# A change to a kernel

A Trainium2 kernel in raw Bass. Each change is traced through the code before it is run; then its result is given, and at the end why.

## The inputs

From the reference program:

~~~python
D_MODEL = 2048
BATCH = 1
SEQ = 256
DEPTH = 1
CHUNK = 64
HEAD_DIM = 128
SWA_Q_HEADS = 8
SWA_KV_HEADS = 2
WINDOW = 128
WINDOW_CHUNKS = WINDOW // CHUNK
SB_HEADS = 8
SB_BLOCK = 128
DN_HEADS = 8
DN_CONV = 4
SWA_Q_W = SWA_Q_HEADS * HEAD_DIM
SWA_KV_W = SWA_KV_HEADS * HEAD_DIM
SB_W = SB_HEADS * HEAD_DIM
DN_W = DN_HEADS * HEAD_DIM
IN_WIDTHS = (SWA_Q_W, SWA_KV_W, SWA_KV_W,
             SB_W, SB_W, SB_W,
             3 * DN_W, DN_HEADS, DN_HEADS, DN_W,
             D_MODEL, D_MODEL, D_MODEL)
N_IN = sum(IN_WIDTHS)
N_GROUPS = 4
EXPERTS_PER_GROUP = 8
N_EXPERTS = N_GROUPS * EXPERTS_PER_GROUP
TOP_K = 2
D_EXPERT = 512
MOE_BLOCK = 128
PLE_DIM = 256
kernel_name = "hybrid_swa_stickbreak_gdn_hiermoe"
~~~

The reference program's inputs, by name, type and shape:

~~~text
x: float32 [1, 256, 2048]
p: float32 [1, 1, 256, 256]
mix_norm: float32 [1, 2048]
w_in: float32 [1, 2048, 14864]
swa_q_norm: float32 [1, 128]
swa_k_norm: float32 [1, 128]
swa_sinks: float32 [1, 8]
sb_q_norm: float32 [1, 128]
sb_k_norm: float32 [1, 128]
dn_conv: float32 [1, 4, 3072]
dn_a_log: float32 [1, 8]
dn_dt_bias: float32 [1, 8]
dn_out_norm: float32 [1, 128]
w_branch_a: float32 [1, 1024, 2048]
w_branch_b: float32 [1, 1024, 2048]
w_branch_c: float32 [1, 1024, 2048]
w_out: float32 [1, 2048, 2048]
ffn_norm: float32 [1, 2048]
w_group: float32 [1, 2048, 4]
b_group: float32 [1, 4]
w_router: float32 [1, 2048, 32]
b_router: float32 [1, 32]
w_e_gate: float32 [1, 32, 2048, 512]
w_e_up: float32 [1, 32, 2048, 512]
w_e_down: float32 [1, 32, 512, 2048]
ple_norm: float32 [1, 2048]
w_ple_gate: float32 [1, 2048, 2048]
w_ple_proj: float32 [1, 256, 2048]
~~~

## The kernel

This version passes the check below. Parts that the changes do not touch are left out, as marked.

~~~python
import concourse.bass as bass
from concourse import mybir
from contextlib import ExitStack
F32 = mybir.dt.float32
F32R = mybir.dt.float32r
I32 = mybir.dt.int32
ALU = mybir.AluOpType
ACT = mybir.ActivationFunctionType
AX = mybir.AxisListType
ds = bass.ds
P = 128
D = 2048
KT = D // P
S = 256
TT = S // P
CH = 64
NCH = S // CH
NH = 8
SWQ, SWK, SWV = 0, 1024, 1280
SBQ, SBK, SBV = 1536, 2560, 3584
DNQ, DNK, DNV, DNAB, DNZ = 4608, 5632, 6656, 7680, 7696
GATE = 8720
N_IN = GATE + 3 * D
NE, NG, EPG = 32, 4, 8
DE = 512
WIN = 32
NSLOT = 2 * S
PLE = 256
HS = P ** -0.5
EPS = 1e-6
BIG = 1e30
F_NGC, F_BETA, F_BEG, F_KD, F_SINK, F_CONV = 0, 2, 4, 6, 8, 9
NF = 21
SMALL, LATE = 11, 9
EXP_LN_SET = 6
PAIRS, PRO = 4, 4
NG_U, NU = 72, 88
def gate_units(i):
    return range(4) if i == 0 else range(6 * i - 2, 6 * i + 2)
def branch_units(i):
    return range(6 * i + 8, 6 * i + 10) if i < 11 else range(70, 72)
def out_units(n):
    return range(NG_U + 4 * n, NG_U + 4 * n + 4)
FIRST = 17
TRANSPOSE_AT = (26, 44, 62, 73)
# ... lines 46 to 52 stand in the diff
    ctx = ExitStack()
    with ctx:
        def sb(name, shape, dt=F32):
            return ctx.enter_context(nc.sbuf_tensor(name, shape, dt))
        sems = {}
        base = {name: (group, i) for group, names in (
            ("pool_step", ("ab_zero", "iota", "ident", "consts")),
            ("pe_step", ("ksw_ss", "rows_bc", "abT", "vT", "ab_tok", "gc", "lT_mm", "logits", "pT_mm", "counts", "places", "slots")),
            ("act_step", ("x_squares0", "x_rms0", "x_squares1", "x_rms", "x_n1", "ksw_sq", "ksw_rt", "v_raw", "abT_sb", "vt_sw", "ab_sp", "gc_exp", "x1_rms", "gexps")),
            ("dve_step", ("eps", "x_bias0", "x_n0", "x_bias1", "w_hi0", "rb", "kT_sw", "ab_v", "g", "gc_sb", "maxes", "chosen", "pT", "windows",
                          "jobs"))) for i, name in enumerate(names)}
        base.update(x3T_in=("xnT_in", 8), late_in=("x_in0", 16), x_in=("x_half0", 16), wpp_in=("x_half1", 16))
        for b in range(PAIRS):
            base[f"ufull{b}"] = (f"full{b}", 16 * (1 + 2 * NH))
        base["u_hi"], base["u_lo"] = ("w_hi", PRO + 8 * NH), ("v_lo", 4 * NH + 2)
        for b in PL_PIECE:
            base[f"plfull{b}"] = (f"mfull{b}", 16 * (NE // 2 if b < 2 else NE))
        def sem(name):
            name = base.get(name, (name, 0))[0]
            if name not in sems:
                sems[name] = ctx.enter_context(nc.semaphore(name))
            return sems[name]
        def event(name, n):
            name, before = base.get(name, (name, 0))
            return sem(name), n + before
        ring_at = -(-nc.sbuf_base // 32) * 32
        ring = sb("ring", [P, 24576])
        x_tok_at = -(-nc.sbuf_base // 32) * 32
        x_tok = sb("x_tok", [P, TT, D])
# ... lines 82 to 105 left out
        za, sp = tmp(384), tmp(384)
# ... lines 107 to 131 left out
        rs2 = sb("rs2", [P, 8])
# ... lines 133 to 141 left out
        dn_hi, dn_lo = (nc.alloc_sbuf_tensor_at(name, [P, 512], F32R, offset=places[of])
                        for name, of in (("dn_hi", "r_dn"), ("dn_lo", "sq_dn")))
# ... lines 144 to 166 left out
        pple = mo[:, 0:4096].rearrange("p (t n) -> p t n", t=TT)
# ... lines 168 to 179 left out
        plh = [nc.alloc_sbuf_tensor_at(f"plh{i}", [P, 8, 512], F32R, offset=o) for i, o in enumerate((hp_at, ring_at + 16384 * 2))]
        pll = [nc.alloc_sbuf_tensor_at(f"pll{i}", [P, 8, 512], F32R, offset=ring_at + 16384 * PL_PIECE[i]) for i in range(4)]
# ... lines 182 to 195 left out
        NPL = 8
        pl_slot = [ring[:, 4096 * i:4096 * i + 4096].rearrange("p (t n) -> p t n", t=8) for i in PL_PIECE]
        pe_e = [mo[:, 8192 + 512 * i:8704 + 512 * i] for i in range(2)]
        dump3 = ring[:, 20480:22528]
        wpp = pple
        bank = [ctx.enter_context(nc.psum_tensor(f"bank{i}", [P, 512], F32)) for i in range(8)]
        BLOCKS = (slice(0, CH), slice(CH, P))
# ... lines 203 to 214 left out
        wpg_v = w_ple_gate.rearrange("a (t p) n -> p (a t) n", p=P)
        wpp_v = w_ple_proj.rearrange("a (t p) n -> p (a t) n", p=P)
        out_v = out.rearrange("a (t p) n -> p (a t) n", p=P)
# ... lines 218 to 222 left out
        def _(sp):
            for t in range(TT):
                for name, c in (("x_in", 0), ("x_half", D // 2)):
                    sp.dma_start(x_tok[:, t, c:c + D // 2], x.rearrange("a (t p) n -> p (a t) n", p=P)[:, t, c:c + D // 2])\
                      .then_inc(sem(f"{name}{t}"), 16)
            sp.dma_start(ng[:], mix_norm.rearrange("a (t p) -> p (a t)", p=P)).then_inc(sem("ng_in"), 16)
            for s, c in enumerate((SWK, SWK + P, SWV, SWV + P)):
# ... lines 230 to 245 left out
            for i, (to, of) in enumerate(small):
                sp.dma_start(to, of).then_inc(sem("small_in"), 16)
            assert len(small) == SMALL and len(convs + late) == LATE
            for s in range(8):
                for to, of in (convs if s == 2 else late if s == 4 else []):
                    sp.dma_start(to, of).then_inc(sem("late_in"), 16)
# ... lines 252 to 258 left out
            def unit_load(u):
# ... lines 260 to 263 left out
                if u >= NG_U:
                    n, k = (u - NG_U) // 4, 4 * ((u - NG_U) % 4)
                    of = w_out_v[:, k:k + 4, 512 * n:512 * n + 512]
                else:
                    for i in range(12):
                        n, b = i // 3, i % 3
                        if u in gate_units(i):
                            k = 4 * (u - gate_units(i)[0])
                            of = w_in_v[:, k:k + 4, GATE + b * D + 512 * n:GATE + b * D + 512 * n + 512]
                        if u in branch_units(i):
                            k = 4 * (u - branch_units(i)[0])
                            of = w_br_v[b][:, k:k + 4, 512 * n:512 * n + 512]
                sp.dma_start(unit_slot[u % PAIRS], of).then_inc(sem(f"ufull{u % PAIRS}"), 16)
# ... lines 277 to 286 left out
            for u in range(NU):
# ... lines 288 to 290 left out
                if u == 74:
# ... lines 292 to 295 left out
                    sp.dma_start(x_tok[:], x.rearrange("a (t p) n -> p (a t) n", p=P)).then_inc(sem("x_in"), 16)
# ... lines 297 to 311 left out
            def later_pieces(h, odd, skip_up=False):
                e = 2 * h + odd
                first = isinstance(h, int) and h == 0
                if not first:
                    before = blocks_before(e - 1)
                    for i in range(3):
                        if skip_up and i == 2:
                            continue
                        sp.wait_ge(*event(f"mused{i}", before))
                        expert_piece(i, e, odd).then_inc(sem(f"mfull{i + 6 * odd}"), 16)
                before = blocks_before(e)
                if first:
                    sp.wait_ge(*event("mused2", before))
                    expert_piece(2, e + 1).then_inc(sem("mfull2"), 16)
                for i in range(3, 6):
                    sp.wait_ge(*event(f"mused{i}" if i < 5 else "y_mm", before))
                    expert_piece(i, e).then_inc(sem(f"mfull{i}"), 16)
            later_pieces(0, 1)
            later_pieces(1, 0, True)
            later_pieces(1, 1)
            with sp.Fori(2, NE // 2) as h:
                for odd in range(2):
                    later_pieces(h, odd)
            before = blocks_before(NE - 1)
            blocks = before + sp.value_load(jobs[0:1, 0, NE - 1:NE], min_val=0, max_val=7) + 1
            for u in range(NPL):
                if u < 4:
                    sp.wait_ge(*event(f"mused{PL_PIECE[u]}", before if u < 2 else blocks))
# ... lines 340 to 352 stand in the diff
            pool.iota(ioi, pattern=[[1, NSLOT + WIN]], base=0, channel_multiplier=0)
            pool.memset(r_dn, 0.0).then_inc(sem("ab_zero"), 1)
            pool.memset(ident[:], 0.0)
            pool.memset(ones[:], 1.0)
            pool.memset(nones[:], -1.0)
            pool.memset(capsb[:], 0.0)
            pool.memset(capdn, 0.0)
            pool.memset(masksw[:], 0.0)
            pool.memset(row_cols, 0.0)
            pool.drain()
            pool.tensor_copy(iota[:], ioi).then_inc(sem("iota"), 1)
            sel_(out=ident[:], in_=ident[:], compare_op=ALU.not_equal, fill=1.0, base=0, pattern=[[-1, P]],
                 channel_multiplier=1).then_inc(sem("ident"), 1)
            sel_(out=negL[:], in_=nones[:], compare_op=ALU.is_ge, fill=0.0, base=0, pattern=[[-1, P]], channel_multiplier=1)
            sel_(out=upper[:], in_=ones[:], compare_op=ALU.is_gt, fill=0.0, base=0, pattern=[[1, P]], channel_multiplier=-1)
            for b in (0, 2):
                sel_(out=capsb[:, b, :], in_=capsb[:, b, :], compare_op=ALU.is_gt, fill=-BIG, base=0,
                     pattern=[[1, P]], channel_multiplier=-1)
            sel_(out=capdn, in_=capdn, compare_op=ALU.is_ge, fill=-BIG, base=0, pattern=[[1, P]], channel_multiplier=-1)
            sel_(out=nmask, in_=nones[:], compare_op=ALU.is_gt, fill=0.0, base=0, pattern=[[1, P]], channel_multiplier=-1)
            sel_(out=cumc, in_=ones[:], compare_op=ALU.is_ge, fill=0.0, base=0, pattern=[[1, P]], channel_multiplier=-1)
            sel_(out=sufc, in_=ones[:], compare_op=ALU.is_gt, fill=0.0, base=0, pattern=[[-1, P]], channel_multiplier=1)
            pool.drain()
            pool.memset(masksw[CH:P, 1, CH:P], -BIG)
            pool.drain()
            pool.memset(masksw[0:CH, 0, CH:P], -BIG)
            pool.memset(masksw[0:CH, 2, CH:P], -BIG)
            pool.drain()
            pool.memset(masksw[:, 1, 0:CH], -BIG)
            pool.tensor_scalar(desc[:, 0:NG], iota[:, 0:NG], -1.0, float(NG), ALU.mult, ALU.add)
            pool.tensor_scalar(desc[:, NG:NG + NE], iota[:, 0:NE], -1.0, float(NE), ALU.mult, ALU.add)
            pool.tensor_scalar(thr[:], iota[0:NE, 0:8], float(WIN), float(WIN), ALU.mult, ALU.add)
# ... lines 385 to 411 left out
        def _(pe):
# ... lines 413 to 425 left out
            def tile(to, p, t, lo, part=0, parts=1, hold=None):
                steps = [(w_, x_, k) for w_, x_ in ((wh[p], xh), (wh[p], xl), (wl[p], xh)) for k in range(KT)]
# ... lines 428 to 430 left out
                for i in range(part * n, part * n + n):
                    w_, x_, k = steps[i]
# ... lines 433 to 436 left out
                    m = mm(to, w_[:, k, :], x_[:, k, :], start=(i == 0), stop=(i == len(steps) - 1))
                return m
            def key_pass(g, w_, x_, part, ready=()):
                for k in range(KT):
# ... lines 441 to 443 left out
                    m = mm(bank[0][:, g * S:g * S + S], w_[:, k, :], x_[:, k, :], start=(g + part + k == 0),
                           stop=(part == 2 and k == KT - 1), skip_group_check=True)
# ... lines 446 to 463 left out
            for k0 in range(0, KT, 4):
                for i, x_ in enumerate(x_parts):
                    for j in range(4):
                        m = mm(bank[7][32 * j:32 * j + 32, 0:S], abw[:, k0 + j, :], x_[:, k0 + j, :], start=(k0 + i == 0),
# ... lines 468 to 474 left out
            def wide(h, q, hold=None):
# ... lines 476 to 481 left out
                for i in range(*PIECES[q % 4]):
# ... lines 483 to 486 left out
                    if i < KT:
                        m = mm(to[:].rearrange("p (a n) -> p a n", a=2), wh[p][:, i, :], xhl[:, :, i, :], start=(i == 0), stop=False,
                               skip_group_check=True)
                    else:
                        m = mm(to[:, 0:S], wl[p][:, i - KT, :], xh[:, i - KT, :], start=False, stop=(i == 2 * KT - 1),
                               skip_group_check=True)
                if q % 4 == 3:
                    m.then_inc(sem("tile_mm"), 1)
            def mix(m, n, dense):
# ... lines 496 to 515 left out
                mm(bank[3][:, 0:S], kk[:, 0:P], qk_sb[:, 0:S], start=True, stop=False, skip_group_check=True)
                mm(bank[3][:, S:S + P], kk[:, P:S], qk_sb[:, P:S], start=False, stop=False, skip_group_check=True)\
# ... lines 518 to 539 left out
                mm(bank[3][:, 0:S], negL[:], sp[:, 0:S], start=False, stop=False, skip_group_check=True)
                mm(bank[3][:, P:S], nones[:], sp[:, S:S + P], start=False, stop=False, skip_group_check=True)
                mm(bank[3][:, S:S + P], negL[:], sp[:, S:S + P], start=False, stop=True, skip_group_check=True)\
# ... lines 543 to 553 left out
                for r in range(6):
                    dense(13 + r, lambda: (pe.wait_ge(*event("dn_round", 6 * n - 5 + r)),
                                           pe.wait_ge(*event("dn_roundp", 6 * n - 5 + r))))
                    for t in range(TT):
                        for i, rows_ in enumerate(BLOCKS):
                            if r < 5:
                                w_ = powT[rows_, t, 0, :] if r else nT[rows_, t, CH * i:CH * i + CH]
                                mm(pm_psum[BLOCKS[1 - i], t, :], w_, pm[rows_, t, :], start=True, stop=True)
                        for i, rows_ in enumerate(BLOCKS):
# ... lines 563 to 565 left out
                            elif r < 5:
# ... lines 567 to 570 left out
                    if r == 0:
                        pe.wait_ge(*event("sw_pT", n))
                        pe.wait_ge(*event("sb_v", n))
                        mm(bank[2][:, 0:S], v_sw[:, 0:P], pT[:, 0:S], start=True, stop=False, skip_group_check=True)
                        mm(bank[2][:, P:S], v_sw[:, P:S], pT[:, S:3 * P], start=False, stop=True, skip_group_check=True)\
                            .then_inc(sem("sw_av"), 1)
                    if r == 1:
                        pe.wait_ge(*event("sb_a", n))
                        pe.wait_ge(*event("sw_out", n))
                        mm(bank[2][:, S:2 * S], v_sb[:, 0, :], am[:, 0:S], start=True, stop=False, skip_group_check=True)
                        mm(bank[2][:, S + P:2 * S], v_sb[:, 1, :], am[:, S:3 * P], start=False, stop=True,
                           skip_group_check=True).then_inc(sem("sb_av"), 1)
# ... lines 583 to 631 left out
            def row_products(of):
                for g in range(4):
                    m = mm(bank[3 + g][:], ones[32 * g:32 * g + 32, :], of[32 * g:32 * g + 32, 0:512], start=True, stop=True)
# ... lines 635 to 652 left out
            def unit(u, to, hi, lo, k0, first, last, a=0, b=24, hold=None):
                p = u % PAIRS
                steps = [(x_, w_, t, k) for x_, w_ in ((hi, uh), (lo, uh), (hi, ul)) for t in range(TT) for k in range(4)]
                if a == 0:
                    pe.wait_ge(*event("u_hi", u + 1))
                for j in range(a, b):
                    x_, w_, t, k = steps[j]
                    if j == 16 and u == 1:
                        pe.wait_ge(*event("w_lo", 4 * NH + 2))
                    elif j == 16:
# ... lines 663 to 665 left out
                    m = mm(to[t][:], x_(k0 + k, t), w_[p][:, k, :], start=(first and j < 8 and k == 0),
                           stop=(last and j >= 16 and k == 3))
                if b == 24:
                    m.then_inc(sem("unit_mm"), 1)
            tok = lambda t: slice(t * P, t * P + P)
# ... lines 671 to 690 left out
            def branch(i):
# ... lines 692 to 694 left out
                elif i >= 1:
# ... lines 696 to 716 left out
            def x1_transposes(n):
                for t in range(TT):
# ... lines 719 to 721 left out
                    for j in range(4):
                        m = pe.transpose(bank[4 + t][:, j * P:j * P + P], x_tok[:, t, (4 * n + j) * P:(4 * n + j) * P + P], ident[:])
# ... lines 724 to 768 left out
            mm(bank[7][:, 0:32], upper[:], O[:, 0, :], start=True, stop=False, skip_group_check=True)
            mm(bank[7][:, 32:64], upper[:], O[:, 1, :], start=False, stop=False, skip_group_check=True)
            mm(bank[7][:, 32:64], ones[:], O[:, 0, :], start=False, stop=False, skip_group_check=True)
            pe.wait_ge(*event("windows", 1))
            for t in range(TT):
                m = mm(bank[7][:, t * 32:t * 32 + 32], cntb, upper[0:NE, 0:NE], start=False, stop=(t == 1),
                       skip_group_check=True)
# ... lines 776 to 786 left out
            def window(v, gate_full, full, odd, first=False):
                at = (2, 3, 0, 1) if first else (0, 1, 2, 3)
# ... lines 789 to 801 left out
                for i, b in ((0, 0), (1, 0), (2, 1), (3, 1)):
# ... lines 803 to 814 left out
                    elif i == 3:
# ... lines 816 to 839 left out
            def expert(h, odd):
                e = 2 * h + odd
                gate_full, full = (h + 1) * 16, (e + 1) * 16
                first = isinstance(h, int) and e == 0
                w0 = 0 if first else pe.value_load(jobs[0:1, 1, ds(e, 1)], min_val=0, max_val=64)
                more = pe.value_load(jobs[0:1, 0, ds(e, 1)], min_val=0, max_val=7)
                with pe.Fori(0, more + 1) as w:
                    window(w0 + w + 1, gate_full, full, odd, first)
            def ple_part(n):
                for t in range(TT):
                    for j in range(2):
                        m = mm(bank[t][:], kT_sw[:, j, t * P:t * P + P], wpp[:, j, ds(n * 512, 512)],
                               start=(j == 0), stop=(j == 1))
                m.then_inc(sem("pple_mm"), 1)
            pe.wait_ge(*event("jobs", 1))
            pe.wait_ge(*event("h_tok", 2))
            pe.wait_ge(*event("wpp_in", 16))
            expert(0, 0)
            expert(0, 1)
            expert(1, 0)
            expert(1, 1)
            with pe.Fori(2, 6) as h:
                for odd in range(2):
                    expert(h, odd)
                ple_part(h - 2)
            with pe.Fori(6, NE // 2) as h:
                for odd in range(2):
                    expert(h, odd)
# ... lines 868 to 908 stand in the diff
            for u in range(2):
                pe.wait_ge(*event("p_lo", u + 1))
                for t in range(TT):
                    m = ple_mm(u, t, 2, last=(u == 1))
                m.then_inc(sem("ple_used"), 1)
            for u in range(2, NPL - 1):
                pe.wait_ge(*event("p_hi", 2 * u + 2))
                for product in range(3):
                    if product == 2:
                        pe.wait_ge(*event("p_lo", u + 1))
                    for t in range(TT):
                        m = ple_mm(u, t, product, first=(u % 2 == 0 and product == 0), last=(u % 2 == 1 and product == 2))
                    if product == 1:
# ... lines 922 to 933 stand in the diff
        def _(act):
            def f(out, in_, func, **kw):
                return act.activation(out, in_, func, **kw)
            def load_exp_ln():
                act.add_instruction(mybir.InstLoadActFuncSet(act_func_set_id=EXP_LN_SET, name=nc.get_next_instruction_name(),
                                                             engine=mybir.EngineType.Activation))
            def inverse_root(to, of, scale):
                f(to, of, ACT.Ln, scale=scale, bias=epsb[:, 0:1])
                act.drain()
                return f(to, to, ACT.Exp, scale=-0.5)
            load_exp_ln()
            act.wait_ge(*event("eps", 1))
            for t in range(TT):
                for i, c in enumerate(range(0, D, D // 2)):
                    act.wait_ge(*event(f"{('x_in', 'x_half')[i]}{t}", 16))
                    f(dump[:, c:c + D // 2], x_tok[:, t, c:c + D // 2], ACT.Square, accum_out=rs2[:, 2 * i + t:2 * i + t + 1])
                    d = act.drain()
                    if i == 0:
                        d.then_inc(sem(f"x_squares{t}"), 1)
                act.wait_ge(*event(f"x_bias{t}", 1))
                f(rs2[:, 4 + t:5 + t], rs2[:, 2 + t:3 + t], ACT.Ln, scale=1.0 / D, bias=rs2[:, 6 + t:7 + t])
                act.drain()
                f(rs2[:, 4 + t:5 + t], rs2[:, 4 + t:5 + t], ACT.Exp, scale=-0.5).then_inc(sem("x_rms" if t else "x_rms0"), 1)
            act.drain()
            f(x_n[:, 1, :], x_tok[:, 1, :], ACT.Copy, scale=rs2[:, 5:6]).then_inc(sem("x_n1"), 1)
            act.drain()
            def hi(h, s):
                p, before = s % PAIRS, 0 if isinstance(h, int) and h < 0 else 1 + 2 * h + s // PAIRS
# ... lines 962 to 991 left out
            f(gt[:, 5, :].rearrange("p (t h) -> p t h", t=TT), ab_psum[:, :, 8:16], ACT.Exp, scale=-1.0)
            act.drain()
            f(gt[:, 1, :], gt[:, 1, :], ACT.Exp, scale=-1.0)
# ... lines 995 to 1005 left out
            def mix(n, evac, hi, sigmoid_conv):
# ... lines 1007 to 1031 left out
                f(za, za, ACT.Exp, scale=-1.0)
# ... lines 1033 to 1038 left out
                f(kbg, bank[6][:, P:S], ACT.Copy, scale=hs[:, F_BEG + 1:F_BEG + 2])
                f(kdec, bank[6][:, 0:P], ACT.Copy, scale=hs[:, F_KD:F_KD + 1])
                for t in range(TT):
                    i = f(vb[:, t * P:t * P + P], bank[6][:, S + t * P:S + t * P + P], ACT.Copy,
                          scale=hs[:, F_BETA + t:F_BETA + t + 1])
# ... lines 1044 to 1059 left out
                for r in range(5):
# ... lines 1061 to 1069 left out
                    if r == 4:
                        f(ez, raw_z, ACT.Sigmoid).then_inc(sem("z_sig"), 1)
# ... lines 1072 to 1081 left out
                f(nwT, bank[7][:, 0:P], ACT.Copy, scale=-1.0).then_inc(sem("dn_nw"), 1)
# ... lines 1083 to 1093 left out
            def conv_sig(n):
                act.wait_ge(*event("dn_conv", n))
                f(ex, cv, ACT.Sigmoid).then_inc(sem("dn_sig"), 1)
# ... lines 1097 to 1108 left out
            def sig(i):
# ... lines 1110 to 1112 left out
                for t in range(TT):
                    f(esig[t], bank[2 * (i % 2) + t][:], ACT.Sigmoid).then_inc(sem("gsig"), 1)
# ... lines 1115 to 1119 left out
            def x1_squares(n):
                for t in range(TT):
                    act.wait_ge(*event("x1", 2 * n + t + 1))
                    f(ysb, x_tok[:, t, n * 512:n * 512 + 512], ACT.Square,
# ... lines 1124 to 1131 left out
            for u in range(11, NU):
                if u % 6 == 1 and 13 <= u <= 73:
                    sig((u - 7) // 6)
                if u - 3 in TRANSPOSE_AT:
                    merged_hi(TRANSPOSE_AT.index(u - 3))
# ... lines 1137 to 1143 left out
            f(lT, bank[6][0:NG + NE, 0:S], ACT.Copy).then_inc(sem("lT"), 1)
            x1_squares(3)
            for t in range(TT):
                f(sm[:, 8 + 4 * t:12 + 4 * t], sm[:, 4 * t:4 * t + 4], ACT.Copy, accum_out=rs2[:, t:t + 1])
            act.drain()
            inverse_root(rs2[:, 4:6], rs2[:, 0:2], 1.0 / D).then_inc(sem("x1_rms"), 1)
            act.drain()
            for t in range(TT):
                f(h_tok[:, t, :, :], x_tok[:, t, :].rearrange("p (c k) -> p k c", k=KT), ACT.Copy,
                  scale=rs2[:, 4 + t:5 + t]).then_inc(sem("h_tok"), 1)
            act.wait_ge(*event("maxes", 1))
            f(rsm[:, 8, :], rsm[:, 7, :], ACT.Exp)
            for t in range(TT):
                f(lg[:, t, 0:NG], lg[:, t, 0:NG], ACT.Exp, bias=rsm[:, 6, t:t + 1], accum_out=rsm[:, 9, t:t + 1])
            act.drain().then_inc(sem("gexps"), 1)
            def window(v):
                act.wait_ge(*event("gate_mm", v))
                f(eg, bank[0][:, 0:P], ACT.Sigmoid).then_inc(sem("gate_sig"), 1)
                act.wait_ge(*event("swT_mm", v))
                f(swT, bank[2][:, 0:S].rearrange("p (t n) -> p t n", t=TT), ACT.Copy).then_inc(sem("swT"), 1)
                act.wait_ge(*event("hT_mm", v))
                f(hT, bank[2][:, S:S + P], ACT.Copy).then_inc(sem("hidT"), 1)
                act.wait_ge(*event("y_mm", v))
                f(ysb, bank[3][:], ACT.Copy).then_inc(sem("y"), 1)
            act.wait_ge(*event("jobs", 1))
            with act.Fori(0, NE) as e:
                more = act.value_load(jobs[0:1, 0, ds(e, 1)], min_val=0, max_val=7)
                w0 = act.value_load(jobs[0:1, 1, ds(e, 1)], min_val=0, max_val=64)
# ... lines 1172 to 1178 stand in the diff
            def ple_hi(q):
# ... lines 1180 to 1187 stand in the diff
                for k in range(4 * half, 4 * half + 4):
# ... lines 1189 to 1206 stand in the diff
                act.drain()
            inverse_root(rs2[:, 4:6], rs2[:, 0:2], 1.0 / D)
            act.drain()
            for q in range(4, 8):
                ple_hi(q)
            for n in range(4):
                for t in range(TT):
# ... lines 1214 to 1220 stand in the diff
        def _(dve):
            tt, ts, stt = dve.tensor_tensor, dve.tensor_scalar, dve.scalar_tensor_tensor
            def nxt():
                dve.drain()
            dve.memset(epsb[:], EPS).then_inc(sem("eps"), 1)
            dve.memset(raw_dn[:, :, 0:3], 0.0)
            dve.wait_ge(*event("ident", 1))
            dve.tensor_tensor(ab_sel[:], ident[:, 0:16], ident[:, 32:48], ALU.add)
            dve.drain()
            dve.tensor_tensor(ab_sel[:], ab_sel[:], ident[:, 64:80], ALU.add)
            dve.drain()
            dve.tensor_tensor(ab_sel[:], ab_sel[:], ident[:, 96:112], ALU.add)
            def x_bias(t):
                dve.wait_ge(*event(f"x_squares{t}", 1))
                ts(rs2[:, 6 + t:7 + t], rs2[:, t:t + 1], 1.0 / D, EPS, ALU.mult, ALU.add).then_inc(sem(f"x_bias{t}"), 1)
            x_bias(0)
            dve.wait_ge(*event("x_rms0", 1))
            ts(x_n[:, 0, :], x_tok[:, 0, :], rs2[:, 4:5], None, ALU.mult).then_inc(sem("x_n0"), 1)
            x_bias(1)
            dve.wait_ge(*event("ng_in", 16))
            for i in range(8):
                t, k = i // 4, 4 * (i % 4)
                dve.wait_ge(*event("xnT_in", i + 1))
                tt(xnT[:, k:k + 4, t * P:t * P + P], bank[2 + i % 4][:].rearrange("p (k n) -> p k n", k=4),
                   bc(ng[:, k:k + 4].unsqueeze(2), [P, 4, P]), ALU.mult).then_inc(sem("xnT"), 1)
            dve.wait_ge(*event("full0", 16))
            dve.tensor_copy(wh[0][:], slot[0]).then_inc(sem("w_hi0"), 1)
            for k in range(0, KT, 4):
# ... lines 1249 to 1272 left out
            tt(g_(0), ab_psum[:, :, 0:8], bc(rb[:, 0:8].unsqueeze(1), [P, TT, 8]), ALU.add).then_inc(sem("ab_v"), 1)
            dve.wait_ge(*event("ab_sp", 1))
            stt(g_(2), g_(0), 0.0, g_(1), ALU.max, ALU.add)
            ts(gt[:, 5, :], gt[:, 5, :], 1.0, None, ALU.add)
# ... lines 1277 to 1290 left out
            def add_halves(s, h):
# ... lines 1292 to 1294 left out
                dve.tensor_reduce(to, bank[s % 2][:].rearrange("p (a n) -> p n a", a=2), AX.X, ALU.add).then_inc(sem("raw"), 1)
# ... lines 1296 to 1318 left out
            def tap(j, n):
# ... lines 1320 to 1323 left out
                for part in range(3):
# ... lines 1325 to 1327 left out
                    else:
                        i = stt(o, raw_dn[:, part, j:j + S], w, o, ALU.mult, ALU.add)
# ... lines 1330 to 1334 left out
            def mix(n, next_tap, next_silu, lo, evac):
# ... lines 1336 to 1348 left out
                for t in range(TT):
                    i = stt(decT[:, t * P:t * P + P], G[:, t * P:t * P + P], hs[:, F_NGC + t:F_NGC + t + 1], capdn,
                            ALU.add, ALU.min)
# ... lines 1352 to 1357 left out
                stt(sp, bank[3][:, 0:384], 0.0, za, ALU.max, ALU.add)
# ... lines 1359 to 1364 left out
                tt(smx, bank[4][:, 0:384], masksw[:].rearrange("p b n -> p (b n)"), ALU.add)
# ... lines 1366 to 1378 left out
                for i, rows_ in enumerate(BLOCKS):
                    tt(powT[rows_, :, 1, :], nT[rows_, :, CH * i:CH * i + CH],
                       bc(ident[rows_, CH * i:CH * i + CH].unsqueeze(1), [CH, TT, CH]), ALU.add)
# ... lines 1382 to 1386 left out
                tt(sm[:, 8:10], sm[:, 4:6], sm[:, 6:8], ALU.add)
# ... lines 1388 to 1394 left out
                for r in range(6):
                    dve.wait_ge(*event("dn_sqr", 6 * n - 5 + r))
                    if r < 5:
                        i = dve.tensor_copy(powT[:, :, 0, :], pow_psum[:, :, 0, :])
                        if r:
                            i = tt(powT[:, :, 1, :], pow_psum[:, :, 1, :], powT[:, :, 1, :], ALU.add)
                        i.then_inc(sem("dn_round"), 1)
                    else:
                        for j, rows_ in enumerate(BLOCKS):
                            i = tt(inv[rows_, :, CH * j:CH * j + CH], pow_psum[rows_, :, 1, :], powT[rows_, :, 1, :], ALU.add)
# ... lines 1405 to 1460 left out
            def prod(i):
# ... lines 1462 to 1469 left out
                for t in range(TT):
                    if b:
                        tt(macc[t], macc[t], esig[t], ALU.add).then_inc(sem("merging"), 1)
# ... lines 1473 to 1479 left out
            def x1_add(n):
                dve.wait_ge(*event("unit_mm", out_units(n)[3] + 1))
                dve.wait_ge(*event("x_in", 16))
                for t in range(TT):
                    o = x_tok[:, t, n * 512:n * 512 + 512]
                    tt(o, o, bank[2 * (n % 2) + t][:], ALU.add).then_inc(sem("x1"), 1)
# ... lines 1486 to 1496 left out
            for u in range(11, NU):
# ... lines 1498 to 1501 left out
                if u - 3 in TRANSPOSE_AT:
                    merged_lo(TRANSPOSE_AT.index(u - 3))
# ... lines 1504 to 1515 left out
            for t in range(TT):
                stt(lg[:, t, :], bank[7][:, 36 * t:36 * t + 36], rs2[:, 4 + t:5 + t], rb[:, 24:60], ALU.mult, ALU.add)
# ... lines 1518 to 1538 left out
            for t in range(TT):
                e4 = el[:, t, :].rearrange("p (g e) -> p g e", g=NG)
                tt(e4, e4, bc(gm[:, t, :].unsqueeze(2), [P, NG, EPG]), ALU.add)
            nxt()
            def first_max(m, first, one_hot, scratch):
# ... lines 1544 to 1549 left out
                dve.tensor_reduce(R(first), scratch, AX.X, ALU.max)
                nxt()
                tt(one_hot, bc(desc[:, NG:].unsqueeze(1), [P, TT, NE]), b8(first, NE), ALU.is_equal)
# ... lines 1553 to 1555 left out
            stt(el, oh1, -3e38, el, ALU.mult, ALU.add)
# ... lines 1557 to 1560 left out
            tt(O, oh1, oh2, ALU.add).then_inc(sem("chosen"), 1)
# ... lines 1562 to 1568 left out
            dve.tensor_reduce(thr[:, 0:1], cmp8[:], AX.X, ALU.add)
            nxt()
            ts(nwb, bc(thr[:, 0:1], [NE, P]), 1.0, None, ALU.add).then_inc(sem("windows"), 1)
            dve.wait_ge(*event("gexps", 1))
            ts(R(10), R(8), 1.0, None, ALU.add)
# ... lines 1574 to 1583 left out
            tt(posw[:, 2:4, :], rt[:, 7], rt[:, 8], ALU.add)
            dve.wait_ge(*event("places", 1))
            pos = bank[7][:, 0:64].rearrange("p (t e) -> p t e", t=TT)
            stt(rt[:, 9], pos, 1.0, O, ALU.add, ALU.mult)
# ... lines 1588 to 1595 left out
            def projected(n):
                dve.wait_ge(*event("pple_mm", n + 1))
                for t in range(TT):
                    dve.tensor_copy(pple[:, t, ds(n * 512, 512)], bank[t][:])
            def add(v, t):
                dve.wait_ge(*event("c_mm", 2 * v - 1 + t))
                for j in range(4):
                    o = x_tok[:, t, j * 512:j * 512 + 512]
                    i = tt(o, o, bank[4 + j][:], ALU.add)
                i.then_inc(sem("x2"), 1)
            def window(v, c):
# ... lines 1607 to 1615 left out
                add(v, 0)
                dve.wait_ge(*event("gate_sig", v))
                tt(eg, eg, bank[0][:, 0:P], ALU.mult)
                for t in range(TT):
                    i = ts(sw[:, t, :].rearrange("p (j s) -> p j s", j=4), bc(iota[:, ds(c, WIN)].unsqueeze(1), [P, 4, WIN]),
                           pw[:, t:t + 1], pw[:, 2 + t:3 + t], ALU.is_equal, ALU.mult)
                i.then_inc(sem("sw"), 1)
                nxt()
                dve.wait_ge(*event("up_mm", v))
                tt(hh, eg, bank[1][:, 0:P], ALU.mult).then_inc(sem("hidden"), 1)
                add(v, 1)
            def expert(e):
                if not isinstance(e, int):
                    w0 = dve.value_load(jobs[0:1, 1, ds(e, 1)], min_val=0, max_val=64)
                    c0 = dve.value_load(jobs[0:1, 2, ds(e, 1)], min_val=0, max_val=NSLOT)
                else:
                    w0 = c0 = 0
                more = dve.value_load(jobs[0:1, 0, ds(e, 1)], min_val=0, max_val=7)
                dve.tensor_copy(pw[:], posw[:, :, ds(e, 1)].rearrange("p a e -> p (a e)"))
                nxt()
                with dve.Fori(0, more + 1) as w:
                    c = nc.s_assert_within(c0 + w * WIN, 0, NSLOT, skip_runtime_bounds_check_because=
                                           "a window starts before its expert's last slot")
                    window(w0 + w + 1, c)
            expert(0)
            with dve.Fori(1, 4) as e:
                expert(e)
            with dve.Fori(2, 6) as h:
                expert(2 * h)
                expert(2 * h + 1)
                projected(h - 2)
# ... lines 1647 to 1660 stand in the diff
                for k in range(8):
                    if k % 4 == 0:
                        dve.wait_ge(*event("p_hi", 2 * u + k // 4 + 1))
                    i = stt(pll[u % 4][:, k, :], pl_slot[u % 4][:, k, :], ngp[:, 8 * (u % 2) + k:8 * (u % 2) + k + 1],
                            plh[u % 2][:, k, :], ALU.mult, ALU.subtract)
                i.then_inc(sem("p_lo"), 1)
            for i in range(6):
                chunk_add(i)
            chunk_lo(0)
# ... lines 1670 to 1684 stand in the diff
                result(n)
                for u in (2 * n + 4, 2 * n + 5):
                    if u < NPL:
                        ple_lo(u)
_INS = ["x", "p", "mix_norm", "w_in", "swa_q_norm", "swa_k_norm", "swa_sinks", "sb_q_norm", "sb_k_norm", "dn_conv",
        "dn_a_log", "dn_dt_bias", "dn_out_norm", "w_branch_a", "w_branch_b", "w_branch_c", "w_out", "ffn_norm",
        "w_group", "b_group", "w_router", "b_router", "w_e_gate", "w_e_up", "w_e_down", "ple_norm", "w_ple_gate",
        "w_ple_proj"]
def kernel(**inputs):
    import numpy as _np
    import concourse.bacc as _bacc
    from concourse.bass_utils import run_bass_kernel_spmd as _run
    nc = _bacc.Bacc("TRN2", target_bir_lowering=False, num_devices=1, dynamic_dma_scratch_size=512)
    arrays, args = {}, []
    for name in _INS:
        a = _np.ascontiguousarray(inputs[name])
        arrays[f"in_{name}"] = a
        args.append(nc.dram_tensor(f"in_{name}", a.shape, mybir.dt.from_np(a.dtype), kind="ExternalInput").ap())
    args.append(nc.dram_tensor("out_0", (1, S, D), F32, kind="ExternalOutput").ap())
    hybrid_trunk(nc, *args)
    r = _run(nc, [arrays], core_ids=[0])
    return r.results[0]["out_0"]
~~~

## The check

Each version is built for the chip and then run in the instruction-level simulator with its race detector on. The run must end, and the outputs must be finite and agree with the reference within bounds. A version can fail by a data race, a semaphore race, a deadlock, NaN or inf, wrong values, a read of memory that it has not written, or a refusal by the build. The simulator fills memory that was never written with NaN and refuses most reads of bytes that still belong to an earlier tile.

## Change 1, to the kernel above

~~~diff
--- before.py
+++ after.py
@@ -46,7 +46,8 @@
 PL_PIECE = (0, 1, 3, 4)
 CHUNK_BANK = (0, 1, 2, 3, 4, 5, 0, 1)
 ACC_BANK = (6, 4, 2, 0)
-CHUNK_ORDER = (0, 1, 4, 5, 2, 3, 6, 7)
+CHUNKS = tuple((t, j) for j in range(4) for t in range(TT))
+HALVES = (slice(0, 256), slice(256, 512))
 def hybrid_trunk(nc, x, p, mix_norm, w_in, swa_q_norm, swa_k_norm, swa_sinks, sb_q_norm, sb_k_norm, dn_conv,
                  dn_a_log, dn_dt_bias, dn_out_norm, w_branch_a, w_branch_b, w_branch_c, w_out, ffn_norm, w_group,
                  b_group, w_router, b_router, w_e_gate, w_e_up, w_e_down, ple_norm, w_ple_gate, w_ple_proj, out):
@@ -340,13 +341,16 @@
                 else:
                     sp.wait_ge(*event("ple_used", u - 3))
                 n, k = u // 2, 8 * (u % 2)
-                sp.dma_start(pl_slot[u % 4], wpg_v[:, k:k + 8, n * 512:n * 512 + 512]).then_inc(sem(f"plfull{PL_PIECE[u % 4]}"), 16)
+                for a, b in ((0, 4), (4, 8)) if u == 0 else ((0, 8),):
+                    sp.dma_start(pl_slot[u % 4][:, a:b, :], wpg_v[:, k + a:k + b, n * 512:n * 512 + 512])\
+                        .then_inc(sem("pl_head" if b == 4 else f"plfull{PL_PIECE[u % 4]}"), 16)
             for n in range(4):
                 for t in range(TT):
-                    sp.wait_ge(*event("result", 2 * n + t + 1))
-                    sp.dma_start(out_v[:, t, n * 512:n * 512 + 512], x_tok[:, t, n * 512:n * 512 + 512])\
-                      .then_inc(sem("stored"), 16)
-            sp.wait_ge(*event("stored", 16 * 8))
+                    for half, c in enumerate(HALVES if (n, t) == (3, 1) else (slice(0, 512),)):
+                        sp.wait_ge(*event("result", 2 * n + t + 1 + half))
+                        c = slice(512 * n + c.start, 512 * n + c.stop)
+                        sp.dma_start(out_v[:, t, c], x_tok[:, t, c]).then_inc(sem("stored"), 16)
+            sp.wait_ge(*event("stored", 16 * 9))
         @block.gpsimd
         def _(pool):
             sel_ = pool.affine_select
@@ -868,41 +872,42 @@
             more = pe.value_load(jobs[0:1, 0, NE - 1:NE], min_val=0, max_val=7)
             w0 = pe.value_load(jobs[0:1, 1, NE - 1:NE], min_val=0, max_val=64)
             def last_rows(i):
-                t, j = i // 4, i % 4
+                t, j = CHUNKS[i]
                 if i >= 6:
                     pe.wait_ge(*event("x3_lo", i - 5))
                 mm(bank[CHUNK_BANK[i]][:], swT[32 * j:32 * j + 32, t, :], ysb[32 * j:32 * j + 32, :], start=True, stop=True)\
                     .then_inc(sem("last_mm"), 1)
             def chunk_T(i):
-                t, j = i // 4, i % 4
+                t, j = CHUNKS[i]
                 pe.wait_ge(*event("x2_last", i + 1))
                 for k in range(4):
                     m = pe.transpose(bank[CHUNK_BANK[i]][:, k * P:k * P + P],
                                      x_tok[:, t, (4 * j + k) * P:(4 * j + k) * P + P], ident[:])
                 m.then_inc(sem("x3T_in"), 1)
-            def ple_mm(u, t, product, ks=range(8), first=False, last=False):
+            def ple_mm(u, t, product, ks=range(8), first=False, last=False, c=slice(0, 512)):
                 x_, w_ = ((x3h, plh[u % 2]), (x3l, plh[u % 2]), (x3h, pll[u % 4]))[product]
                 for k in ks:
-                    m = mm(bank[ACC_BANK[u // 2] + t][:], x_[:, 8 * (u % 2) + k, t * P:t * P + P], w_[:, k, :],
+                    m = mm(bank[ACC_BANK[u // 2] + t][:, c], x_[:, 8 * (u % 2) + k, t * P:t * P + P], w_[:, k, c],
+                           skip_group_check=(c in HALVES),
                            start=(first and k == 0), stop=(last and k == 7))
                 return m
             pe.wait_ge(*event("y", w0 + more + 2))
             pe.wait_ge(*event("x2", 2 * (w0 + more) + 3))
             for i in range(6):
                 last_rows(i)
-            for i in range(6):
+            for i in range(4):
                 chunk_T(i)
-            last_rows(6)
-            last_rows(7)
             for q in range(4):
                 u, ks = q // 2, range(4 * (q % 2), 4 * (q % 2) + 4)
                 pe.wait_ge(*event("p_hi", q + 1))
-                if q == 1:
-                    chunk_T(6)
-                    chunk_T(7)
                 for product in range(2):
+                    if q < 2 and product == 1:
+                        chunk_T(4 + 2 * q)
+                        chunk_T(5 + 2 * q)
                     for t in range(TT):
-                        pe.wait_ge(*event(("x3_hi", "x3_lo")[product], CHUNK_ORDER.index(4 * t + q) + 1))
+                        pe.wait_ge(*event(("x3_hi", "x3_lo")[product], 2 * q + t + 1))
+                        if q == 0 and product == 1:
+                            last_rows(6 + t)
                         m = ple_mm(u, t, product, ks, first=(q == 0 and product == 0))
                 if q % 2:
                     m.then_inc(sem("plh_used"), 1)
@@ -922,12 +927,13 @@
                         m.then_inc(sem("plh_used"), 1)
                 m.then_inc(sem("ple_used"), 1)
             pe.wait_ge(*event("p_hi", 16))
-            for t in range(TT):
-                for product in range(3):
-                    if product == 2:
-                        pe.wait_ge(*event("p_lo", 8))
-                    m = ple_mm(NPL - 1, t, product, last=(product == 2))
-                m.then_inc(sem("ple_used"), 1)
+            for t, cs in ((0, (slice(0, 512),)), (1, HALVES)):
+                for c in cs:
+                    for product in range(3):
+                        if product == 2:
+                            pe.wait_ge(*event("p_lo", 8))
+                        m = ple_mm(NPL - 1, t, product, last=(product == 2), c=c)
+                    m.then_inc(sem("ple_used"), 1)
         def bc(ap, shape):
             return ap.to_broadcast(shape)
         @block.scalar
@@ -1172,7 +1178,7 @@
                 with act.Fori(0, more + 1) as w:
                     window(w0 + w + 1)
             def chunk_hi(i):
-                t, j = i // 4, i % 4
+                t, j = CHUNKS[i]
                 act.wait_ge(*event("x3T_in", i + 1))
                 f(x3h[:, 4 * j:4 * j + 4, t * P:t * P + P], bank[CHUNK_BANK[i]][:].rearrange("p (k n) -> p k n", k=4), ACT.Copy)\
                     .then_inc(sem("x3_hi"), 1)
@@ -1180,8 +1186,11 @@
                 u, half = q // 2, q % 2
                 if q == 0:
                     act.wait_ge(*event("late_in", 16 * LATE))
+                if q == 0:
+                    act.wait_ge(*event("pl_head", 16))
+                elif half == 0 or u == 0:
+                    act.wait_ge(*event(f"plfull{PL_PIECE[u % 4]}", 16 * (u // 4 + 1)))
                 if half == 0:
-                    act.wait_ge(*event(f"plfull{PL_PIECE[u % 4]}", 16 * (u // 4 + 1)))
                     if u >= 2:
                         act.wait_ge(*event("plh_used", u - 1))
                         act.wait_ge(*event("p_lo", u - 1))
@@ -1189,18 +1198,10 @@
                     i = f(plh[u % 2][:, k, :], pl_slot[u % 4][:, k, :], ACT.Copy,
                           scale=ngp[:, 8 * (u % 2) + k:8 * (u % 2) + k + 1])
                 i.then_inc(sem("p_hi"), 1)
-            chunk_hi(0)
-            chunk_hi(1)
-            ple_hi(0)
-            chunk_hi(4)
-            chunk_hi(5)
-            ple_hi(1)
-            chunk_hi(2)
-            chunk_hi(3)
-            chunk_hi(6)
-            chunk_hi(7)
-            ple_hi(2)
-            ple_hi(3)
+            for q in range(4):
+                ple_hi(q)
+                chunk_hi(2 * q)
+                chunk_hi(2 * q + 1)
             load_exp_ln()
             for t in range(TT):
                 f(dump3, x_tok[:, t, :], ACT.Square, accum_out=rs2[:, t:t + 1])
@@ -1214,7 +1215,11 @@
                     act.wait_ge(*event("ple_used", 2 * n + 2 if n < 3 else 8 + t))
                     if n:
                         act.wait_ge(*event("result", 2 * n - 1 + t))
-                    f(pe_e[t], bank[ACC_BANK[n] + t][:], ACT.Sigmoid, scale=rs2[:, 4 + t:5 + t]).then_inc(sem("ple_sig"), 1)
+                    for half, c in enumerate(HALVES if (n, t) == (3, 1) else (slice(0, 512),)):
+                        if half:
+                            act.wait_ge(*event("ple_used", 10))
+                        f(pe_e[t][:, c], bank[ACC_BANK[n] + t][:, c], ACT.Sigmoid, scale=rs2[:, 4 + t:5 + t])\
+                            .then_inc(sem("ple_sig"), 1)
                 for q in range(4 * n + 8, min(4 * n + 12, 2 * NPL)):
                     ple_hi(q)
         @block.vector
@@ -1647,14 +1652,14 @@
             with dve.Fori(12, NE) as e:
                 expert(e)
             def chunk_add(i):
-                t, j = i // 4, i % 4
+                t, j = CHUNKS[i]
                 o = x_tok[:, t, j * 512:j * 512 + 512]
                 dve.wait_ge(*event("last_mm", i + 1))
                 tt(o, o, bank[CHUNK_BANK[i]][:], ALU.add).then_inc(sem("x2_last"), 1)
             def chunk_lo(i):
-                t, j = i // 4, i % 4
+                t, j = CHUNKS[i]
                 hi = x3h[:, 4 * j:4 * j + 4, t * P:t * P + P]
-                dve.wait_ge(*event("x3_hi", CHUNK_ORDER.index(i) + 1))
+                dve.wait_ge(*event("x3_hi", i + 1))
                 tt(x3l[:, 4 * j:4 * j + 4, t * P:t * P + P], bank[CHUNK_BANK[i]][:].rearrange("p (k n) -> p k n", k=4), hi,
                    ALU.subtract).then_inc(sem("x3_lo"), 1)
             def ple_lo(u):
@@ -1670,15 +1675,16 @@
             chunk_lo(1)
             chunk_add(6)
             chunk_add(7)
-            for i in CHUNK_ORDER[2:]:
+            for i in range(2, 8):
                 chunk_lo(i)
             def result(n):
                 for t in range(TT):
-                    c = slice(n * 512, n * 512 + 512)
-                    dve.wait_ge(*event("ple_sig", 2 * n + t + 1))
-                    tt(pe_e[t], pe_e[t], pple[:, t, c], ALU.mult)
-                    nxt()
-                    tt(x_tok[:, t, c], x_tok[:, t, c], pe_e[t], ALU.add).then_inc(sem("result"), 1)
+                    for half, of in enumerate(HALVES if (n, t) == (3, 1) else (slice(0, 512),)):
+                        c = slice(n * 512 + of.start, n * 512 + of.stop)
+                        dve.wait_ge(*event("ple_sig", 2 * n + t + 1 + half))
+                        tt(pe_e[t][:, of], pe_e[t][:, of], pple[:, t, c], ALU.mult)
+                        nxt()
+                        tt(x_tok[:, t, c], x_tok[:, t, c], pe_e[t][:, of], ALU.add).then_inc(sem("result"), 1)
             for u in range(4):
                 ple_lo(u)
             for n in range(4):
~~~

### Trace

1. Hunks in diff order.
   - `CHUNK_ORDER` is replaced by `CHUNKS` (t fastest), and `HALVES` is added.
   - SP: the load of `pl_slot[0]` for u = 0 splits, with its head on a new semaphore `pl_head`. The last store splits in halves, and `stored` goes to 16*9.
   - PE: `last_rows` and `chunk_T` use `CHUNKS`. `ple_mm` gains a column slice `c` and `skip_group_check`. The q loop interleaves `chunk_T(4..7)` and `last_rows(6/7)`. The last unit splits t = 1 by `HALVES`.
   - ACT: `chunk_hi` is reindexed, `ple_hi` waits on `pl_head`, the order becomes ple_hi(q), chunk_hi(2q), chunk_hi(2q+1), and the last sigmoid is halved.
   - DVE: `chunk_add`, `chunk_lo` and `result` are reindexed or halved.

2. `CHUNKS` gives 0:(0,0), 1:(1,0), 2:(0,1), 3:(1,1), 4:(0,2), 5:(1,2), 6:(0,3), 7:(1,3). Chunk (t, j=q) has index 2q+t, and the PE waits for `2 * q + t + 1`. For q = 0 these are 1 and 2, for q = 1 they are 3 and 4, and for q = 3 they are 7 and 8. ACT raises `x3_hi` in order 0..7, and DVE raises `x3_lo` in order 0..7. K tiles agree: q = 1 has u = 0 and ks 4..7, which are the tiles of j = 1.

3. Does the new PE order deadlock? PE issues last_rows 0..5 and chunk_T 0..3, then waits p_hi 1. ACT reaches ple_hi(0) first, needing only `late_in` and `pl_head`, so p_hi 1 arrives. chunk_hi(0) and (1) have x3T_in 1 and 2. At product 1 of q = 0, chunk_T(4) and (5) wait x2_last 5 and 6, which come from DVE's first six adds. DVE then does chunk_lo 0 and 1, so x3_lo 1 and 2 release last_rows(6) and (7). DVE's chunk_add(6) and (7) get last_mm 7 and 8, and x2_last 7 and 8 free chunk_T(6) and (7) at q = 1. ACT's chunk_hi(6) needs x3T_in 7, issued before PE's wait for p_hi 3. There is no cycle.

4. Is bank 0 or 1 reused too early? last_rows(6) overwrites bank 0 behind `x3_lo` 1, meaning chunk_lo(0) has read it, which itself waited for x3_hi 1. Bank 1 goes the same way with 2. chunk_T(6) waits for x2_last 7. Accumulators: n = 1 uses banks 4 and 5, first written at u = 2, after x3_lo 5 and 6 were waited for at q = 2. n = 2 uses 2 and 3, after x3_lo 3 and 4. n = 3 uses 0 and 1, after 7 and 8. n = 0 uses 6 and 7, behind the `x2` wait. Closed.

5. Split load. The u = 0 head (k 0..3) posts `pl_head` 16, and the tail posts `plfull0`, a total of 256+16 = 272 on mfull0. ple_hi(0) waits `pl_head` and reads k 0..3. ple_hi(1) has half 1 and u == 0, so it waits for plfull0 at 16*1 plus 256, then reads k 4..7. DVE's ple_lo(0) waits p_hi 1 before touching k 0..3 of the slot and p_hi 2 before k 4..7. At u = 4 the wait is 16*2, one more increment, as before. The new name has its own semaphore; the Trainium skill gives 256 per core, and the total cannot be counted from the printed lines.

6. ple_hi(0) now precedes chunk_hi(0): could `plh[0]` at `hp_at` still be read? ACT has just finished its last window, which waited `y_mm` for the final v. The owner and last reader of `hp_at` are in left-out lines, so no fault is established. `plh[1]` is written by ple_hi(2), after chunk_hi(3) and thus x3T_in 4.

7. Counts at the tail. `ple_used`: u = 0 and 1 give 2, u = 2..6 bring 7, t = 0 gives 8, t = 1 half 0 gives 9, half 1 gives 10. ACT waits 8, then 9, then 10. `ple_sig` is 7, 8, 9, and DVE waits 2n+t+1+half = 7, 8, 9. `result` is 7, 8, 9, matched by SP. Stores number 7+2 = 9, so 144 is right. `pe_e[1]` halves are disjoint bytes, and each DVE product waits its own sigmoid.

8. Values in the halves: `c in HALVES` compares slices by equality, so it is False for slice(0, 512). At u = 7 `start` is False throughout, so no written-bits are cleared, and the second half accumulates on what u = 6 put in columns 256..511. Each half runs products 0, 1, 2 over its own columns of `w_[:, k, c]`, so the sums are complete. Group checking is switched off for those matmuls.

9. Who touches bank 1 once half 0 is done? PE runs `for c in cs:` for t = 1 into `bank[ACC_BANK[3] + 1]` = bank 1. After 24 matmuls on columns 0..255, `m.then_inc(sem("ple_used"), 1)` makes 9. PE goes straight on to 24 matmuls writing columns 256..511 of that same bank; its only wait there is `p_lo` 8, already met in half 0. ACT waits `event("ple_used", 8 + t)` = 9 and `result` 6, then reads `bank[ACC_BANK[n] + t][:, c]` with c = 0..255, which is bank 1 on all 128 partitions.

10. Is anything ordering that read against the second half's writes? PE has no wait on `ple_sig` between halves, and ACT asks for 10 only before the second sigmoid. `result` 6 belongs to n = 2, and p_lo 8 comes from DVE after result(1), so neither orders ACT's read behind half 1. The columns are disjoint, so no byte is shared, but a bank is. The Trainium skill's PSUM page says TensorE writing while ScalarE reads the same bank × quadrant raises a collision, disjoint columns included, and that hardware does not arbitrate. Both use all four quadrants, so quadrants do not save it.

11. Can timing keep them apart? Half 1 is 24 matmuls of 256 columns issued directly behind half 0, while ACT is released at half 0's last completion. Only a sigmoid of t = 0 or a late `result` 6 could delay ACT, and neither is an ordering. Before the change, t = 0 and t = 1 used separate banks, so ACT read bank 0 while PE wrote bank 1. The printed attention code also keeps banks serial: `sw_out` is awaited before the other half of bank 2 is written.

12. Weighing. Reindexing, the split load, the counts and the waits come out consistent. The one unordered pair is PE's write of bank 1 columns 256..511 against ACT's read of columns 0..255, and overlap is likely on ordinary schedules. A checker that works by bank would report it, while one that works only by bytes would not. The left-out owner of `hp_at` and the semaphore total are smaller doubts. The forecast is a PSUM bank conflict in the last PLE unit.

Verdict before the run: it fails with a data race (chance of passing: 32 in 100).

### Result

The version failed with a data race.

~~~text
PsumBankConflict: PSUM bank conflict (core 0): Activation READ(bank1) and the earlier PE WRITE(bank1) both use PSUM bank 1, partitions 0-31, and nothing orders them: the earlier instruction is PE instruction #11037 and engine Activation is only synchronized with PE instructions through #11032.
Prior Instruction I-6803 :  PE Matmult out=[dt.float32@bank1_set+256:[[512, 128], [1, 256]]] in=[dt.float32r@plh1_63_set+2304:[[4096, 128], [1, 256]], dt.float32r@x3h_60_set+3200:[[4096, 128], [1, 128]]] start_tensor_calc=False stop_tensor_calc=False tile_size=(128, 128) tile_position=(0, 0) 
Current Instruction I-7640 : ACT Activation wait:S[result]>=6 out=[dt.float32@mo_set+8704:[[10240, 128], [1, 256]]] in=[dt.float32@bank1_set:[[512, 128], [1, 256]], 0, dt.float32@rs2_set+5:[[8, 128], [1, 1]], 0] func=ActivationFunctionType.Sigmoid  update:S[ple_sig]++1
~~~

## Trying a fix

Steps 9 and 10 found this. I-6803, PE #11037, writes `bank1_set+256`, half 1; I-7640, released by #11032 and `result` 6, reads half 0. The repair must order half 1's writes after that read: `ple_sig` 8. A wait for `ple_used` 10 on ACT would end the overlap.

~~~diff
--- before.py
+++ after.py
@@ -930,4 +930,6 @@
             for t, cs in ((0, (slice(0, 512),)), (1, HALVES)):
                 for c in cs:
+                    if c == HALVES[1]:
+                        pe.wait_ge(*event("ple_sig", 8))
                     for product in range(3):
                         if product == 2:
~~~

`ple_sig` is 7 after t = 0 and 8 after the first half, so half 1 begins only once bank 1 has been read, and ACT's second read already waits for `ple_used` 10. ACT needs only `ple_used` 9 and `result` 6 to reach 8, neither of which needs half 1, so no cycle arises. Counts are unchanged. DVE's product and the first store may still overlap half 1. The remaining risk is a fault after this point that the stop hid. Chance of passing: 91 in 100.

The patched version stopped with an error in the simulator.

~~~text
RuntimeError: Attempt to read from psum tensor bank1 but that data is in the middle of an accumulation group. 
~~~

### A second try, on top of the first

The first cause stood: the bank conflict is gone and a fault behind it shows. The new message names bank1 but no instruction. In bank 1, u = 6 opens a group of 512 columns with `start` and with group checking on. At u = 7 half 0 stops columns 0..255 under `skip_group_check=(c in HALVES)`, and half 1 has yet to stop the rest. The first halved Sigmoid is therefore likely the refused read, whether the skipped check or the narrower stop leaves the group open. The split in `ple_mm` set this off. Each half can have its own group from u = 6, with one width throughout and the check on. Separate banks also remove the conflict without a wait: bank 6, `ACC_BANK[0]`, is free by then.

~~~diff
--- before.py
+++ after.py
@@ -887,7 +887,7 @@
             def ple_mm(u, t, product, ks=range(8), first=False, last=False, c=slice(0, 512)):
                 x_, w_ = ((x3h, plh[u % 2]), (x3l, plh[u % 2]), (x3h, pll[u % 4]))[product]
+                to = bank[ACC_BANK[0] if c == HALVES[1] else ACC_BANK[u // 2] + t]
                 for k in ks:
-                    m = mm(bank[ACC_BANK[u // 2] + t][:, c], x_[:, 8 * (u % 2) + k, t * P:t * P + P], w_[:, k, c],
-                           skip_group_check=(c in HALVES),
+                    m = mm(to[:, c], x_[:, 8 * (u % 2) + k, t * P:t * P + P], w_[:, k, c],
                            start=(first and k == 0), stop=(last and k == 7))
                 return m
@@ -923,5 +923,7 @@
                         pe.wait_ge(*event("p_lo", u + 1))
                     for t in range(TT):
-                        m = ple_mm(u, t, product, first=(u % 2 == 0 and product == 0), last=(u % 2 == 1 and product == 2))
+                        for c in HALVES if (u, t) == (6, 1) else (slice(0, 512),):
+                            m = ple_mm(u, t, product, first=(u % 2 == 0 and product == 0),
+                                       last=(u % 2 == 1 and product == 2), c=c)
                     if product == 1:
                         m.then_inc(sem("plh_used"), 1)
@@ -930,6 +932,4 @@
             for t, cs in ((0, (slice(0, 512),)), (1, HALVES)):
                 for c in cs:
-                    if c == HALVES[1]:
-                        pe.wait_ge(*event("ple_sig", 8))
                     for product in range(3):
                         if product == 2:
@@ -1221,5 +1221,5 @@
                         if half:
                             act.wait_ge(*event("ple_used", 10))
-                        f(pe_e[t][:, c], bank[ACC_BANK[n] + t][:, c], ACT.Sigmoid, scale=rs2[:, 4 + t:5 + t])\
+                        f(pe_e[t][:, c], bank[ACC_BANK[0] if half else ACC_BANK[n] + t][:, c], ACT.Sigmoid, scale=rs2[:, 4 + t:5 + t])\
                             .then_inc(sem("ple_sig"), 1)
                 for q in range(4 * n + 8, min(4 * n + 12, 2 * NPL)):
~~~

Bank 1 now holds only columns 0..255 and bank 6 only columns 256..511, each started at u = 6 and stopped at u = 7. The start in bank 6 follows `p_hi` 14, which ACT raises after its n = 0 Sigmoid has read that bank. Half 1 then writes bank 6 while ACT reads bank 1. Counts stay the same. The risk is how the group check treats half-width groups, or a fault still hidden. Chance of passing: 88 in 100.

The patched version passed the check.

The run confirms that `HALVES` pass with a bank and a full group each. The patch changed bank, width and `skip_group_check` together, so which of these the simulator needed is untested. It cures the conflict without a wait and keeps the overlap that the first try gave up, at the price of bank 6 and half-width matmuls at u = 6. So the repair did not have to order half 1's writes after the read, as the first try held: a separate bank for each half is enough. The patched version was not run on a chip.

## Why change 1 failed

The deciding rule is by bank and partitions, not by bytes: the first message states it, and the Trainium skill's PSUM page agrees. Before the change t = 0 and t = 1 had a bank each, and ACT read bank 1 only after PE's last write to it.

The second rule is the simulator's: data of a group that was opened with the group check on and is still open may not be read. Splitting u = 7 under `skip_group_check`, while u = 6 had opened the group with the check on, most likely broke it; the message names bank1 but neither the reading instruction nor the group.

The two faults weigh differently on a chip. The first hazard is real wherever the accesses overlap in time: the PSUM page measured TensorE writes against ScalarE reads in one bank × quadrant as `PSUM_COLLISION`, disjoint columns included, with colliding reads mostly wrong. For the second, the same page says that `last_mm` has no observable effect and that a synchronised read inside a group is allowed. The sums of half 0 were complete by then. This kernel on a chip: not run.

The trace in hindsight. The forecast was right, and steps 9 and 10, which decided it, hold. Step 11's remark on `sw_out` rested on left-out lines, since its increment is not printed. Its overlap timing was an estimate; the message reports missing order, not a measured overlap.

Step 8 found the sums complete and noted that group checking was off for the halves. It did not ask how the group that u = 6 opened with checking on would close, which is most likely where the first try stopped.

The result settles step 12's doubt whether the checker works by bank. The patched version keeps `pl_head`, the `CHUNKS` order and the early ple_hi(0) and passes, so step 6's `hp_at` doubt and step 5's semaphore total did not fail this check.

To carry over. When an accumulation is split by columns so that ScalarE can start on the first half early, check whether TensorE still writes the other half in the same PSUM bank and quadrants; disjoint columns do not make that safe without an ordering wait. For the simulator, which refuses a read inside an open group that was opened with the group check on, check too how the group of each part is closed before the part is read. Opening and closing it over the same columns, in a bank of its own and with the group check on, passed here.
